# A change to a kernel

A Trainium2 kernel in Tile for eight cores. Each change is traced through the code before it is run; then its result is given, and at the end why.

## The inputs

From the reference program:

~~~python
D_MODEL = 1024
BATCH = 1
SEQ = 512
DEPTH = 1
N_HEADS = 8
HEAD_DIM = 64
ATTN_WIDTH = N_HEADS * HEAD_DIM
MOBA_BLOCK = 256
MOBA_TOPK = 3
Q_BLOCK = 128
POOL_WINDOWS = (2, 4, 8, 16)
N_POOL_GROUPS = 4
POOL_WIDTH = D_MODEL // 2
POOL_GROUP = POOL_WIDTH // N_POOL_GROUPS
N_BUCKETS = 32
MAX_DISTANCE = 128
D_FF = 2816
CONV_WIDTH = 3
N_BRANCHES = 2
ALPHA = (2.0 * DEPTH) ** 0.25
BETA = (8.0 * DEPTH) ** -0.25
LN_EPS = 1e-5
IN_COLS = 3 * ATTN_WIDTH + POOL_WIDTH + N_BRANCHES * D_MODEL
NEG = -1e30
kernel_name = "hybrid_moba_pool_gated_deepnorm"
_drawn_inputs = setup_float32
def setup_float32(seed: int = 0) -> dict:
    key = jax.random.key(0)
    ks = jax.random.split(key, 20)
    f32 = jnp.float32
    nrm = lambda k, shape, s: jax.random.normal(k, shape, f32) * s
    x = jax.random.normal(ks[0], (BATCH, SEQ, D_MODEL), f32)
    w_in = nrm(ks[1], (DEPTH, D_MODEL, IN_COLS), D_MODEL ** -0.5)
    col_scale = jnp.ones((IN_COLS,), f32).at[2 * ATTN_WIDTH:3 * ATTN_WIDTH].set(BETA)
    w_in = w_in * col_scale
    rel_bias = nrm(ks[2], (N_HEADS, N_BUCKETS), 0.5)
    w_pool_group = nrm(ks[3], (DEPTH, N_POOL_GROUPS, POOL_GROUP, POOL_GROUP), POOL_GROUP ** -0.5)
    pool_scale = 1.0 + nrm(ks[4], (DEPTH, POOL_WIDTH), 0.02)
    w_branch_attn = nrm(ks[5], (DEPTH, ATTN_WIDTH, D_MODEL), ATTN_WIDTH ** -0.5 * BETA)
    w_branch_pool = nrm(ks[6], (DEPTH, POOL_WIDTH, D_MODEL), POOL_WIDTH ** -0.5 * BETA)
    w_out = nrm(ks[7], (DEPTH, D_MODEL, D_MODEL), D_MODEL ** -0.5 * BETA)
    ln1_g = 1.0 + nrm(ks[8], (DEPTH, D_MODEL), 0.02)
    ln1_b = nrm(ks[9], (DEPTH, D_MODEL), 0.02)
    w_ffn_in = nrm(ks[10], (DEPTH, D_MODEL, 2 * D_FF), D_MODEL ** -0.5)
    conv_w = nrm(ks[11], (DEPTH, CONV_WIDTH, D_FF), CONV_WIDTH ** -0.5)
    conv_b = nrm(ks[12], (DEPTH, D_FF), 0.01)
    w_ffn_out = nrm(ks[13], (DEPTH, D_FF, D_MODEL), D_FF ** -0.5 * BETA)
    ln2_g = 1.0 + nrm(ks[14], (DEPTH, D_MODEL), 0.02)
    ln2_b = nrm(ks[15], (DEPTH, D_MODEL), 0.02)
    return {"x": x, "w_in": w_in, "rel_bias": rel_bias, "w_pool_group": w_pool_group,
            "pool_scale": pool_scale, "w_branch_attn": w_branch_attn, "w_branch_pool": w_branch_pool,
            "w_out": w_out, "ln1_g": ln1_g, "ln1_b": ln1_b, "w_ffn_in": w_ffn_in,
            "conv_w": conv_w, "conv_b": conv_b, "w_ffn_out": w_ffn_out,
            "ln2_g": ln2_g, "ln2_b": ln2_b}
def setup_float32(seed=0):
    import zlib
    import numpy as np
    out = dict(_drawn_inputs(seed))
    spreads = {}
    factors = {'rel_bias': 8.0,
     'pool_scale': 25.232,
     'w_branch_attn': 3.195,
     'ln1_g': 2.857,
     'ln1_b': 2.706,
     'conv_b': 22.808,
     'ln2_g': 8.253,
     'ln2_b': 8.231}
    for name, (base, spread) in spreads.items():
        noise = np.random.default_rng([zlib.crc32(name.encode()), seed]).standard_normal(out[name].shape)
        drawn = base * np.exp(spread * noise) if base else spread * noise
        out[name] = __import__('jax').numpy.asarray(drawn.astype(out[name].dtype))
    for name, factor in factors.items():
        out[name] = (out[name] * factor).astype(out[name].dtype)
    return out
def setup_inputs():
    return {k: jnp.asarray(v).astype(jnp.bfloat16) for k, v in setup_float32(0).items()}
~~~

## The kernel

This version passes the check below.

~~~python
import math
import ml_dtypes
import numpy as np
import concourse.bass as bass
from concourse import mybir
from concourse.libnrt import PhysicalAddress, logical_to_physical_core_id
from concourse.replica_groups import get_dma_mask_from_physical
BF = mybir.dt.bfloat16
F32 = mybir.dt.float32
ACT = mybir.ActivationFunctionType
ALU = mybir.AluOpType
AX = mybir.AxisListType
bf16 = ml_dtypes.bfloat16
S, D, H, HD = 512, 1024, 8, 64
FF = 2816
FC = FF // 8
NB = FC // 16
ALPHA = 2.0 ** 0.25
EPS = 1e-5
NF = 639
RA = 1.0 / ALPHA
def input_shard_spec():
    chip = ("core_a", "core_b", "hbm")
    return {"rel_bias": (chip, None), "w_branch_attn": (None, None, chip),
            "w_out": (None, None, "hbm"), "w_ffn_out": (None, None, chip)}
def _bucket_table():
    n = np.arange(0, 512)
    nf = np.maximum(n, 1).astype(np.float32)
    large = 16 + (np.log(nf / np.float32(16)) / np.float32(math.log(8.0)) * np.float32(16)).astype(np.int32)
    large = np.minimum(large, 31)
    return np.where(n < 16, n, large)
def _consts():
    eye = np.eye(128, dtype=np.float32)
    ident = np.concatenate([eye, eye[::-1]], axis=1).astype(bf16)
    bk = _bucket_table()
    oh = np.zeros((33, NF), np.float32)
    for i in range(NF):
        d = 511 - i
        if d < 0:
            oh[32, i] = 1
        else:
            oh[bk[d], i] = 1
    band = np.zeros((8, 128, 304), np.float32)
    k = np.arange(128)[:, None]
    j = np.arange(144)[None, :]
    for c in range(8):
        w = (2, 4, 8, 16)[c // 2]
        m = ((j - k >= 0) & (j - k < w)).astype(np.float32)
        dg = (j == k).astype(np.float32)
        first = m / np.minimum(j + 1, w) - dg
        fhi = first.astype(bf16).astype(np.float32)
        band[c, :, 0:144] = m / w - dg
        band[c, :, 144:288] = fhi
        band[c, :, 288:304] = (first - fhi)[:, :16]
    return ident, oh.astype(bf16), band.astype(bf16)
def kernel(tc, ins, outs):
    nc = tc.nc
    out = outs[0]
    ident_np, oneh_np, band_np = _consts()
    c_ident = nc.inline_tensor(ident_np, name="c_ident")
    c_oneh = nc.inline_tensor(oneh_np, name="c_oneh")
    c_band = nc.inline_tensor(band_np, name="c_band")
    x, w_in = ins["x"], ins["w_in"]
    PSUM = bass.MemoryType.PSUM
    with (
        nc.allow_non_contiguous_dma(reason="small loads"),
        tc.tile_pool(name="w", bufs=1) as wp,
        tc.tile_pool(name="ps", bufs=8, space=PSUM) as pp,
    ):
        ctr = [0]
        def T(shape, dt=BF, name=None):
            ctr[0] += 1
            nm = name or f"t{ctr[0]}"
            return wp.tile(list(shape), dt, name=nm, tag=nm)
        def PS(shape=(128, 512), dt=F32):
            ctr[0] += 1
            return pp.tile(list(shape), dt, name=f"ps{ctr[0]}", tag="ps")
        def after(load, ev):
            tc.add_manual_dep(load.ins, ev.ins.name,
                              mybir.DependencyInfo(mybir.DependencyClass.Sync, mybir.DependencyReason.DATA),
                              reason="keep the DMA queues free for the exchange")
        nt = (8, 8, 6)
        mm = nc.tensor.matmul
        pid = nc.sync.partition_id()
        pair, side = pid // 2, pid % 2
        vpid = nc.vector.partition_id()
        vpair = vpid // 2
        xs = [T([128, D], name=f"x{i}") for i in range(4)]
        ident = T([128, 256], name="ident")
        oneh = T([33, NF], name="oneh")
        rb = T([33, 1], name="rb")
        frow = T([1, NF + 1], name="frow")
        hank = T([128, 512], name="hank")
        wq = T([128, 8, 4, 64], name="wq")
        wg = T([128, 2, 8, 128], name="wg")
        band = T([128, 304], name="band")
        xo = T([128, 2, 256], name="xo")
        wpg = T([128, 4, 128], name="wpg")
        psc4 = T([4, 128], name="psc4")
        wbp = T([128, 4, 128], name="wbp")
        wba = T([128, 4, 128], name="wba")
        wo = T([128, 8, 512], name="wo")
        lnt = [T([128, 2, (256, 128)[i]], name=f"lnt{i}") for i in range(2)]
        cw4 = T([4, FC], name="cw4")
        wfi = T([128, 2, 8, FC], name="wfi")
        wfo = T([128, NB, 128], name="wfo")
        r_a = [T([128, 4, 256], name=f"r_a{i}") for i in range(2)]
        r_p = [T([128, 4, 256], name=f"r_p{i}") for i in range(2)]
        r_m = [T([128, 8, 64], name=f"r_m{i}") for i in range(2)]
        r_hh = [T([128, 2, 8, 2, 64], name=f"r_h{i}") for i in range(2)]
        r_h = [r_hh[k // 2][:, k % 2, :, :, :] for k in range(4)]
        r_g = [[T([128, n, 256], name=f"r_g{a}{i}") for i, n in enumerate(nt)] for a in range(2)]
        r_st = [T([128, 8, n, 6], F32, name=f"r_st{i}") for i, n in enumerate((2, 2, 1, 1, 1, 1))]
        r_fin = [T([128, 8, 128], name=f"r_fin{i}") for i in range(4)]
        shared = [*r_a, *r_p, *r_m, *r_hh, *r_g[0], *r_g[1], *r_st, *r_fin]
        eye = ident[:, 0:128]
        anti = ident[:, 128:256]
        with (
            tc.collective(replica_groups=[list(range(8))], shared_outs=[t[:] for t in shared], sems=22) as cc,
            tc.manual_schedule(),
        ):
            s_ap, s_m = [[cc.sems[0]] * 2, cc.sems[1:3]], cc.sems[3:5]
            s_st, s_fin, s_h = cc.sems[5:11], cc.sems[11:15], cc.sems[15:18]
            s_g = [[cc.sems[18]] * 3, cc.sems[19:22]]
            eps = T([128, 1], F32, name="eps")
            nc.gpsimd.memset(eps[:], EPS * RA * RA)
            wt = T([128, 512], name="wt")
            nc.vector.memset(wt[:], 0.0)
            nc.vector.memset(rb[:], -1e30)
            nc.vector.memset(frow[:, NF:], 0.0)
            pidx = T([1, 4], F32, name="pidx")
            nc.vector.memset(pidx[:, bass.ds(vpair, 1)], 0.0)
            nc.scalar.dma_start(out=ident[:], in_=c_ident[:, :])
            nc.scalar.dma_start(out=xs[1][:], in_=x[0, 128:256, :])
            nc.scalar.dma_start(out=rb[0:32, :], in_=ins["rel_bias"][0, :].unsqueeze(1))
            nc.scalar.dma_start(out=oneh[:], in_=c_oneh[:, :])
            nc.scalar.preload_act_table(ACT.Exp)
            chain = []
            def paced(ld):
                chain.append(ld)
                if len(chain) > depth[0]:
                    after(ld, chain[-1 - depth[0]])
                return ld
            depth = [4]
            def ldx(i):
                nc.sync.dma_start(out=xs[i][:], in_=x[0, i * 128:(i + 1) * 128, :])
            def ldq(t):
                nc.sync.dma_start(
                    out=wq[:, :, t, :],
                    in_=w_in[0, :, bass.ds(pid * 64 + t * 512, 64)].rearrange("(c p) n -> p c n", p=128))
            def ldg(t):
                nc.sync.dma_start(
                    out=wg[:, t, :, :],
                    in_=w_in[0, :, bass.ds(pid * 128 + 2048 + t * 1024, 128)].rearrange("(c p) n -> p c n", p=128))
            def ldo(c):
                paced(nc.sync.dma_start(
                    out=wo[:, 2 * c:2 * c + 2, :],
                    in_=ins["w_out"][0, c * 256:(c + 1) * 256, :].rearrange("(c p) n -> p c n", p=128)))
            def ldi(c2, s):
                paced(nc.sync.dma_start(
                    out=wfi[:, s, c2 * 2:(c2 + 1) * 2, :],
                    in_=ins["w_ffn_in"][0, c2 * 256:(c2 + 1) * 256, bass.ds(pid * FC + s * FF, FC)].rearrange("(c p) n -> p c n", p=128)))
            def ldln(i):
                nme = ("ln1_g", "ln1_b", "ln2_g", "ln2_b")[i]
                if i < 2:
                    src = ins[nme][0, bass.ds(side * 512, 512)].rearrange("(q n) -> q n", q=2).unsqueeze(1).to_broadcast([2, 64, 256])
                else:
                    src = ins[nme][0, bass.ds(pid * 128, 128)].unsqueeze(0).to_broadcast([128, 128])
                nc.sync.dma_start(out=lnt[i // 2][:, i % 2, :], in_=src)
            wfo_r = ins["w_ffn_out"][0].rearrange("(R f) n -> R f n", R=8)
            def ldwfo(t):
                src = wfo_r[:, 128 * t:128 * t + 16 * nt[t], :].rearrange("R (a b) n -> R a b n", a=16)
                paced(nc.sync.dma_start(out=wfo[:, 8 * t:8 * t + nt[t], :], in_=src.rearrange("R a b n -> R a (b n)")))
            warm_ps = PS()
            def warm(n):
                for _ in range(n):
                    mm(warm_ps[:], wt[:, 0:128], wt[:], start=True, stop=True)
            xT = [T([128, 8, 128], name=f"xT{i}") for i in range(4)]
            qT = T([128, S], name="qT")
            kT = T([128, S], name="kT")
            nc.gpsimd.memset(qT[64:128, :], 0.0)
            nc.gpsimd.memset(kT[64:128, :], 0.0)
            def xtr(i):
                for c0, c1, cp in ((0, 5, nc.vector.tensor_copy), (5, 8, nc.scalar.copy)):
                    ps = PS([128, c1 - c0, 128], BF)
                    for c in range(c0, c1):
                        nc.tensor.transpose(ps[:, c - c0, :], xs[i][:, c * 128:(c + 1) * 128], eye)
                    cp(xT[i][:, c0:c1, :], ps[:])
            def qk(i):
                sl = slice(i * 128, (i + 1) * 128)
                ps = PS([128, 128])
                for c in range(8):
                    mm(ps[:], wq[:, c, 0:2, :], xT[i][:, c, :], start=(c == 0), stop=(c == 7))
                nc.scalar.mul(qT[0:64, sl], ps[0:64, :], 0.125)
                nc.scalar.copy(kT[0:64, sl], ps[64:128, :])
            ldx(0)
            ldq(0)
            ldq(1)
            ldx(2)
            warm(6)
            xtr(0)
            xtr(1)
            ldx(3)
            ldq(2)
            ldq(3)
            for i, n, cp in ((0, 320, nc.vector.tensor_copy), (320, NF - 320, nc.scalar.copy)):
                ps = PS()
                mm(ps[0:1, 0:n], rb[:], oneh[:, i:i + n], start=True, stop=True)
                cp(frow[:, i:i + n], ps[0:1, 0:n])
            f1 = frow[:, 0:512]
            hv = [list(q) for q in f1.ap]
            nc.sync.dma_start(out=hank[:], in_=bass.AP(tensor=f1.tensor, offset=f1.offset, ap=[hv[0], [1, 128], [1, 512]]))
            ldg(0)
            nc.sync.dma_start(out=band[:], in_=c_band[bass.ds(pid, 1), :, :].rearrange("o p f -> (o p) f"))
            nc.sync.dma_start(out=psc4[:], in_=ins["pool_scale"][0, :].rearrange("(g d) -> g d", g=4))
            nc.sync.dma_start(out=cw4[0:3, :], in_=ins["conv_w"][0, :, bass.ds(pid * FC, FC)])
            ldg(1)
            nc.sync.dma_start(out=cw4[3:4, :], in_=ins["conv_b"][:, bass.ds(pid * FC, FC)])
            ldln(0)
            ldln(1)
            nc.sync.dma_start(out=wpg[:], in_=ins["w_pool_group"][0].rearrange("g c d -> (g c) d").rearrange("(p b) d -> p b d", b=4))
            nc.sync.dma_start(out=wbp[:], in_=ins["w_branch_pool"][0, :, bass.ds(pid * 128, 128)].rearrange("(g p) n -> p g n", p=128))
            nc.sync.dma_start(out=wba[:], in_=ins["w_branch_attn"][0].rearrange("(p b) n -> p b n", b=4))
            ldo(0)
            ldln(2)
            ldo(1)
            ldln(3)
            for q in range(2):
                nc.sync.dma_start(out=xo[q * 64:(q + 1) * 64, :, :],
                                  in_=x[0].rearrange("(a t) n -> t a n", a=2)[bass.ds(pair * 64, 64), :, bass.ds(side * 512 + q * 256, 256)])
            ldo(2)
            ldo(3)
            qk(0)
            qk(1)
            xtr(2)
            xtr(3)
            qk(2)
            qk(3)
            ev = {}
            sps, pt_ps, o_ps, d_ps, vp_ps, g_ps = {}, {}, {}, {}, {}, {}
            nm = T([128, 4], F32, name="nm")
            P = {i: T([128, 128 * (i + 1)], name=f"P{i}") for i in range(4)}
            den = T([128, 4], F32, name="den")
            rinv = T([128, 4], F32, name="rinv")
            diag = T([128, 4, 128], name="diag")
            PT = {i: T([128, i + 1, 128], name=f"PT{i}") for i in range(4)}
            vpn = [T([128, 2, 128], name=f"vpn{a}") for a in range(2)]
            v1 = [t[:, :, 0:64] for t in vpn]
            pn = [t[:, :, 64:128] for t in vpn]
            tg = {(br, a): T([128, 256], name=f"tg{br}{a}") for br in range(2) for a in range(2)}
            dT = [T([64, 256], name=f"dT{a}") for a in range(2)]
            aT = [T([64, 256], name=f"aT{a}") for a in range(2)]
            m0, m1 = ([T([128, 256], name=f"{nme}{a}") for a in range(2)] for nme in ("m0", "m1"))
            mx = [T([128, 8, 64], name=f"mx{a}") for a in range(2)]
            def twice(ap):
                return ap.rearrange("p (P s) -> p P s", P=4).unsqueeze(2).to_broadcast([ap.shape[0], 4, 2, 64])
            def vp(i):
                a = i // 2
                if a not in vp_ps:
                    vp_ps[a] = PS([128, 2, 128])
                for c in range(8):
                    mm(vp_ps[a][:, i % 2, :], xT[i][:, c, :], wq[:, c, 2:4, :], start=(c == 0), stop=(c == 7))
            def vp_out(a):
                (nc.vector.tensor_copy, nc.scalar.copy)[a](vpn[a][:], vp_ps[a][:])
            def score(i):
                n = 128 * (i + 1)
                ps = sps[i] = PS()
                mm(ps[:, 0:n], qT[:, i * 128:(i + 1) * 128], kT[:, 0:n], start=True, stop=False)
                mm(ps[:, 0:n], anti, hank[:, 384 - 128 * i:512], start=False, stop=True)
            def smax(i):
                smax_m(i)
                smax_e(i)
            def smax_m(i):
                n = 128 * (i + 1)
                nc.vector.tensor_reduce(nm[:, i:i + 1], sps[i][:, 0:n], axis=AX.X, op=ALU.max, negate=True)
            def smax_e(i):
                n = 128 * (i + 1)
                nc.scalar.activation(P[i][:], sps[i][:, 0:n], ACT.Exp, bias=nm[:, i:i + 1], accum_out=den[:, i:i + 1])
            def sdiag(i):
                nc.vector.reciprocal(rinv[:, i:i + 1], den[:, i:i + 1])
                nc.vector.tensor_scalar(diag[:, i, :], eye, rinv[:, i:i + 1], 0.5 * RA, op0=ALU.mult, op1=ALU.mult)
            def ptr(i):
                pt_ps[i] = [PS([128, min(4, i + 1), 128])] if i < 3 else [PS([128, 2, 128]), PS([128, 2, 128])]
                for k in range(i + 1):
                    ps = pt_ps[i][0][:, k, :] if i < 3 else pt_ps[i][k // 2][:, k % 2, :]
                    mm(ps, P[i][:, k * 128:(k + 1) * 128], diag[:, i, :], start=True, stop=True)
            def pv(i):
                a = i // 2
                if a not in o_ps:
                    o_ps[a] = PS([128, 256])
                for k in range(i + 1):
                    mm(o_ps[a][0:64, (i % 2) * 128:(i % 2 + 1) * 128], v1[k // 2][:, k % 2, :], PT[i][:, k, :],
                       start=(k == 0), stop=(k == i))
            def gate(br, a, c0=0, c1=8):
                if c0 == 0:
                    g_ps[br, a] = PS([128, 256])
                for c in range(c0, c1):
                    for i in range(2):
                        mm(g_ps[br, a][:, i * 128:(i + 1) * 128], wg[:, br, c, :], xT[2 * a + i][:, c, :],
                           start=(c == 0 and i == 0), stop=(c == 7 and i == 1), skip_group_check=True)
                if c1 == 8:
                    nc.scalar.activation(tg[br, a][:], g_ps[br, a][:], ACT.Tanh, scale=0.5)
            def send_a(a):
                ev["a", a] = (nc.vector.tensor_copy, nc.scalar.copy)[a](aT[a][:], o_ps[a][0:64, :])
                cc.remote_dma_broadcast_einops(r_a[a][:], aT[a][:], remote_sem=s_ap[a][0],
                                               repeat="R (a b) s -> S (R a) b s", sizes=dict(b=4))
            def diff(a):
                d_ps[a] = ps = PS([128, 256])
                if a == 0:
                    mm(ps[0:64, 0:144], pn[0][:, 0, :], band[:, 144:288], start=True, stop=False, skip_group_check=True)
                    mm(ps[0:64, 0:16], pn[0][:, 0, :], band[:, 288:304], start=False, stop=False, skip_group_check=True)
                else:
                    mm(ps[0:64, 0:144], pn[1][:, 0, :], band[:, 0:144], start=True, stop=False, skip_group_check=True)
                    mm(ps[0:64, 0:16], pn[0][:, 1, :], band[:, 128:144], start=False, stop=False, skip_group_check=True)
                mm(ps[0:64, 128:256], pn[a][:, 1, :], band[:, 0:128], start=False, stop=True, skip_group_check=True)
                ev["d", a] = nc.scalar.copy(dT[a][:], ps[0:64, :])
                cc.remote_dma_broadcast_einops(r_p[a][:], dT[a][:], remote_sem=s_ap[a][1],
                                               repeat="R (a b) s -> S (R a) b s", sizes=dict(b=4))
            def branch_pool(a):
                if a == 0:
                    cc.wait_inc(s_ap[0][0], 32, acquire=[r_p[0][:], r_a[0][:]])
                else:
                    cc.wait_inc(s_ap[1][1], 16, acquire=[r_p[1][:]])
                yp = PS([128, 256])
                for b in range(4):
                    mm(yp[:], wc[:, b, :], r_p[a][:, b, :], start=(b == 0), stop=(b == 3))
                nc.vector.scalar_tensor_tensor(m1[a][:], tg[1, a][:], 1.0, yp[:], op0=ALU.add, op1=ALU.mult)
            def branch_mm(a):
                if a == 1:
                    cc.wait_inc(s_ap[1][0], 16, acquire=[r_a[1][:]])
                ya = PS([128, 256])
                for b in range(4):
                    mm(ya[:], wba[:, b, :], r_a[a][:, b, :], start=(b == 0), stop=(b == 3))
                return ya
            def branch_att(a, ya):
                nc.vector.scalar_tensor_tensor(m0[a][:], tg[0, a][:], 1.0, ya[:], op0=ALU.add, op1=ALU.mult)
            def branch_mix(a):
                ev["m", a] = nc.vector.tensor_tensor(mx[a][:].rearrange("p (P d) s -> p P d s", d=2), twice(m0[a][:]), twice(m1[a][:]), op=ALU.add)
                cc.remote_dma_broadcast_einops(r_m[a][:], mx[a][:], remote_sem=s_m[a], rearrange="R p S s -> S p R s")
            vp(0)
            score(1)
            smax(1)
            score(0)
            smax(0)
            score(3)
            sdiag(1)
            sdiag(0)
            vp(1)
            vp_out(0)
            gate(0, 0, 0, 4)
            ptr(1)
            ptr(0)
            nc.vector.tensor_copy(PT[1][:], pt_ps[1][0][:])
            nc.vector.tensor_copy(PT[0][:], pt_ps[0][0][:])
            score(2)
            diff(0)
            pv(1)
            pv(0)
            send_a(0)
            smax_m(3)
            gate(0, 0, 4, 8)
            sc_ps = PS([128, 4, 4], BF)
            nc.tensor.transpose(sc_ps[:, 0, :], psc4[:], ident[0:4, 0:4])
            psc = T([128, 4], name="psc")
            nc.vector.tensor_copy(psc[:], sc_ps[:, 0, :])
            wt_ps = PS([128, 4, 128], BF)
            for b in range(4):
                nc.tensor.transpose(wt_ps[:, b, :], wpg[:, b, :], eye)
            wpT = T([128, 4, 128], name="wpT")
            nc.scalar.copy(wpT[:], wt_ps[:])
            smax_e(3)
            sw = T([128, 4, 128], name="sw")
            nc.vector.tensor_tensor(sw[:], wbp[:], psc[:].unsqueeze(2).to_broadcast([128, 4, 128]), op=ALU.mult)
            smax(2)
            gate(1, 0)
            wc_ps = PS([128, 4, 128])
            for b in range(4):
                for g in range(4):
                    mm(wc_ps[32 * g:32 * g + 32, b, :], wpT[:, b, 32 * g:32 * g + 32], sw[:, g, :],
                       start=True, stop=True, tile_position=(0, 32 * g), skip_group_check=True)
            wc = T([128, 4, 128], name="wc")
            nc.vector.tensor_scalar(wc[:], wc_ps[:], 0.5 * RA, None, op0=ALU.mult)
            sdiag(3)
            sdiag(2)
            vp(2)
            vp(3)
            vp_out(1)
            branch_pool(0)
            branch_att(0, branch_mm(0))
            branch_mix(0)
            ptr(3)
            nc.scalar.copy(PT[3][:, 2:4, :], pt_ps[3][1][:])
            nc.vector.tensor_copy(PT[3][:, 0:2, :], pt_ps[3][0][:])
            ptr(2)
            nc.vector.tensor_copy(PT[2][:], pt_ps[2][0][:])
            gate(0, 1)
            diff(1)
            pv(3)
            pv(2)
            send_a(1)
            def z_start(r, ws):
                z = PS([128, 256])
                for i, w in enumerate(ws):
                    mm(z[:], w, r, start=(i == 0), stop=False, skip_group_check=True)
                return z
            def z_add(z, lw, rw, last):
                for q in range(2):
                    mm(z[q * 64:(q + 1) * 64, :], lw, rw[:, q * 256:(q + 1) * 256],
                       start=False, stop=last, tile_position=(0, 64 * q), skip_group_check=True)
            class Norm:
                def __init__(self, z, ln, a):
                    self.z, self.ln, self.k = z, ln, 2 * ln + a
                    nme = f"l{ln}{a}"
                    self.m = T([128, 2], F32, name=nme + "m")
                    self.mu = self.m[:, 0:1]
                    self.st = T([128, 6], F32, name=nme + "st")
                    self.sd = T([128, 1], F32, name=nme + "sd")
                    self.rs = T([128, 1], F32, name=nme + "rs")
                    self.t = T([128, 256], name=nme + "t")
                    self.o = T([128, 256], name=nme + "o")
                def stats(self):
                    ev["st", self.k] = nc.vector.bn_stats(self.st[:], self.z[:])
                def share(self):
                    r = r_st[self.k]
                    for dst, src in ((r[:, :, 0, :], self.st[:]), (r[64:128, :, 1, :], self.st[0:64, :]), (r[0:64, :, 1, :], self.st[64:128, :])):
                        cc.remote_dma_broadcast_einops(dst, src, remote_sem=s_st[self.k], repeat="R p s -> S p R s")
                def gather(self):
                    cc.wait_inc(s_st[self.k], 48, acquire=[r_st[self.k][:]])
                def mean(self):
                    r = r_st[self.k][:].rearrange("p (P h) w s -> p P (h w s)", h=2)[:, bass.ds(vpair, 1), :]
                    nc.vector.bn_aggr(self.m[:], r.rearrange("p o (g s) -> p (o g) s", s=6))
                    nc.scalar.activation(self.sd[:], self.m[:, 1:2], ACT.Sqrt, bias=eps[:])
                def center(self):
                    nc.vector.scalar_tensor_tensor(self.t[:], self.z[:], self.mu, lnt[self.ln][:, 0, :], op0=ALU.subtract, op1=ALU.mult)
                def inv(self):
                    nc.vector.reciprocal(self.rs[:], self.sd[:])
                def scale(self, i, n):
                    sl = slice(i * n, (i + 1) * n)
                    nc.vector.scalar_tensor_tensor(self.o[:, sl], self.t[:, sl], self.rs[:], lnt[self.ln][:, 1, sl], op0=ALU.mult, op1=ALU.add)
            class RowNorm:
                def __init__(self, zs, js, k):
                    self.zs, self.js, self.k, n = zs, js, k, len(js)
                    nme = f"r{k}"
                    self.m = T([128, n, 2], F32, name=nme + "m")
                    self.st = T([128, n, 6], F32, name=nme + "st")
                    self.sd = T([128, n], F32, name=nme + "sd")
                    self.rs = T([128, n], F32, name=nme + "rs")
                    self.t = T([128, n, 128], name=nme + "t")
                    for i, j in enumerate(js):
                        o2[j] = T([128, 128], name=f"o2{j}")
                def stats(self):
                    for i, z in enumerate(self.zs):
                        nc.vector.bn_stats(self.st[:, i, :], z)
                def share(self):
                    cc.remote_dma_broadcast_einops(r_st[self.k][:], self.st[:], remote_sem=s_st[self.k], repeat="R p n s -> S p R n s")
                def mean(self):
                    cc.wait_inc(s_st[self.k], 16, acquire=[r_st[self.k][:]])
                    for i in range(len(self.js)):
                        nc.vector.bn_aggr(self.m[:, i, :], r_st[self.k][:, :, i, :])
                    nc.scalar.activation(self.sd[:], self.m[:, :, 1], ACT.Sqrt, bias=eps[:])
                def center(self):
                    for i, z in enumerate(self.zs):
                        nc.vector.scalar_tensor_tensor(self.t[:, i, :], z, self.m[:, i, 0:1], lnt[1][:, 0, :], op0=ALU.subtract, op1=ALU.mult)
                    nc.vector.reciprocal(self.rs[:], self.sd[:])
                def scale(self):
                    for i, j in enumerate(self.js):
                        nc.vector.scalar_tensor_tensor(o2[j][:], self.t[:, i, :], self.rs[:, i:i + 1], lnt[1][:, 1, :], op0=ALU.mult, op1=ALU.add)
            o2 = {}
            hres = [T([128, 256], name=f"hres{a}") for a in range(2)]
            def residual(a):
                src = r_hh[a][:].rearrange("p i (P h) q s -> p i h q P s", h=2)
                src = src[:, bass.ds(vpid % 2, 1), bass.ds(vpid // 4, 1), bass.ds(vpid // 2 % 2, 1), :, :]
                nc.vector.tensor_copy(hres[a][:].rearrange("p (P s) -> p P s", P=4), src.rearrange("p i h q P s -> p (i h q P) s"))
            def z2_start(z, a, i):
                mm(z, hres[a][:, i * 128:(i + 1) * 128], eye, start=True, stop=False, skip_group_check=True)
            z1 = [z_start(xo[:, 0, :], [eye])]
            def project(a):
                cc.wait_inc(s_m[a], 16, acquire=[r_m[a][:]])
                for c in range(8):
                    z_add(z1[a], r_m[a][:, c, :], wo[:, c, :], c == 7)
            A = Norm(z1[0], 0, 0)
            def hsend(a, i):
                hps = PS([128, 128], BF)
                nc.tensor.transpose(hps[:], h1[a][:, i * 128:(i + 1) * 128], eye)
                hT = T([128, 2, 64], name=f"hT{a}{i}")
                ev["h", a, i] = (nc.scalar.copy, nc.vector.tensor_copy)[a](hT[:].rearrange("p q r -> p (q r)"), hps[:])
                k = a * 2 + i
                cc.remote_dma_broadcast_einops(r_h[k][:], hT[:], remote_sem=s_h[min(k, 2)], repeat="R p q s -> S p R q s")
            fps, cv, tail, ge, gT = {}, {}, {}, {}, {}
            def ffn_in(a, s, t, i):
                n = nt[t] * 16
                if (a, s, t) not in fps:
                    fps[a, s, t] = PS([128, 256])
                r = r_h[2 * a + i][:].rearrange("p (P h) q s -> p h q P s", h=2)
                for h in range(2):
                    for q in range(2):
                        mm(fps[a, s, t][0:n, :], wfi[:, s, 4 * h + 2 * q + i, 128 * t:128 * t + n], r[:, h, q, :, :],
                           start=(i == 0 and h == 0 and q == 0), stop=(i == 1 and h == 1 and q == 1))
            def conv(a, t):
                n = nt[t] * 16
                ps = fps[a, 0, t]
                c = cv[a, t] = T([128, 256], F32, name=f"cv{a}{t}")
                nc.scalar.activation(c[0:n, :], ps[0:n, :], ACT.Identity, bias=cw[0:n, t, 3:4], scale=cw[0:n, t, 2:3])
                if a == 0:
                    tail[t] = T([128, 2], F32, name=f"tail{t}")
                    nc.vector.tensor_copy(tail[t][0:n, :], ps[0:n, 254:256])
                def tap(k, d):
                    nc.vector.scalar_tensor_tensor(c[0:n, d:], ps[0:n, 0:256 - d], cw[0:n, t, k:k + 1], c[0:n, d:], op0=ALU.mult, op1=ALU.add)
                    if a == 1:
                        nc.vector.scalar_tensor_tensor(c[0:n, 0:d], tail[t][0:n, 2 - d:2], cw[0:n, t, k:k + 1], c[0:n, 0:d], op0=ALU.mult, op1=ALU.add)
                tap(1, 1)
                tap(0, 2)
            def gelu(a, t):
                n = nt[t] * 16
                ge[a, t] = T([128, 256], BF, name=f"ge{a}{t}")
                nc.scalar.activation(ge[a, t][0:n, :], cv[a, t][0:n, :], ACT.Gelu)
            def glu(a, t):
                n = nt[t] * 16
                g = gT[a, t] = T([n, 256], BF, name=f"gT{a}{t}")
                nc.vector.scalar_tensor_tensor(g[:], fps[a, 1, t][0:n, :], RA, ge[a, t][0:n, :], op0=ALU.mult, op1=ALU.mult)
                cc.remote_dma_broadcast_einops(r_g[a][t][:], g[:], remote_sem=s_g[a][t],
                                               repeat="R (a b) s -> S (R a) b s", sizes=dict(a=16))
            project(0)
            A.stats()
            A.share()
            gate(1, 1)
            gates = {(0, 0): ev["m", 0], (0, 2): ev["d", 1], (0, 3): ev["st", 0]}
            for s in range(2):
                for c2 in range(4):
                    if (s, c2) < (1, 3):
                        ldi(c2, s)
                        if (s, c2) in gates:
                            after(chain[-1], gates[s, c2])
            nc.scalar.preload_act_table(ACT.Sqrt)
            nc.scalar.preload_act_table(ACT.Sqrt)
            branch_pool(1)
            ya = branch_mm(1)
            A.gather()
            A.mean()
            branch_att(1, ya)
            A.center()
            z1.append(z_start(xo[:, 1, :], [eye]))
            B = Norm(z1[1], 0, 1)
            h1 = [A.o, B.o]
            cw_ps = PS([128, 3, 4], BF)
            cw = T([128, 3, 4], F32, name="cw")
            for t in range(3):
                nc.tensor.transpose(cw_ps[0:16 * nt[t], t, :], cw4[:, 128 * t:128 * t + 16 * nt[t]], ident[0:4, 0:4])
            branch_mix(1)
            ldi(3, 1)
            after(chain[-1], ev["m", 1])
            A.inv()
            warm(4)
            A.scale(0, 128)
            A.scale(1, 128)
            nc.vector.tensor_copy(cw[:, 0:2, :], cw_ps[:, 0:2, :])
            nc.vector.tensor_copy(cw[0:96, 2, :], cw_ps[0:96, 2, :])
            hsend(0, 0)
            hsend(0, 1)
            project(1)
            B.stats()
            for k in range(2):
                cc.wait_inc(s_h[k], 16, acquire=[r_h[k][:]])
            ffn_in(0, 0, 0, 0)
            B.share()
            for t in range(3):
                ldwfo(t)
                after(chain[-1], (ev["h", 0, 1], ev["st", 1])[min(t, 1)])
            ffn_in(0, 0, 1, 0)
            ffn_in(0, 0, 2, 0)
            ffn_in(0, 0, 0, 1)
            B.gather()
            B.mean()
            B.center()
            B.inv()
            B.scale(0, 128)
            B.scale(1, 128)
            nc.scalar.preload_act_table(ACT.Gelu)
            ffn_in(0, 0, 1, 1)
            ffn_in(0, 0, 2, 1)
            hsend(1, 0)
            hsend(1, 1)
            ffn_in(0, 1, 0, 0)
            ffn_in(0, 1, 0, 1)
            cc.wait_inc(s_h[2], 32, acquire=[r_h[k][:] for k in range(2, 4)])
            for t in range(3):
                conv(0, t)
            gelu(0, 0)
            glu(0, 0)
            for t in range(1, 3):
                gelu(0, t)
                for i in range(2):
                    ffn_in(0, 1, t, i)
                glu(0, t)
            residual(0)
            for i in range(2):
                ffn_in(1, 0, 0, i)
            conv(1, 0)
            for i in range(2):
                ffn_in(1, 0, 1, i)
            conv(1, 1)
            gelu(1, 0)
            for i in range(2):
                ffn_in(1, 1, 0, i)
            glu(1, 0)
            for i in range(2):
                ffn_in(1, 0, 2, i)
            conv(1, 2)
            gelu(1, 1)
            for i in range(2):
                ffn_in(1, 1, 1, i)
            glu(1, 1)
            gelu(1, 2)
            nc.scalar.preload_act_table(ACT.Sqrt)
            for i in range(2):
                ffn_in(1, 1, 2, i)
            glu(1, 2)
            residual(1)
            def ffn_out(z, a, i, t):
                if i == 0:
                    if a == 1:
                        cc.wait_inc(s_g[1][t], 16, acquire=[r_g[1][t][:]])
                    elif t == 0:
                        cc.wait_inc(s_g[0][0], 48, acquire=[r[:] for r in r_g[0]])
                for b in range(nt[t]):
                    mm(z, r_g[a][t][:, b, i * 128:(i + 1) * 128], wfo[:, 8 * t + b, :],
                       start=False, stop=(t == 2 and b == nt[2] - 1), skip_group_check=True)
            def deliver(j):
                cc.remote_dma_broadcast_einops(r_fin[j][:], o2[j][:], remote_sem=s_fin[j], repeat="R p f -> S p R f")
                cc.wait_inc(s_fin[j], 16, acquire=[r_fin[j][:]])
                nc.sync.dma_start(out=out[0, 128 * j:128 * (j + 1), :], in_=r_fin[j][:].rearrange("p R f -> p (R f)"))
            def deliver_direct(js):
                for arm in tc.SwitchCoreId([mybir.EngineType.Pool, mybir.EngineType.SP]):
                    rank = arm.logical % 8
                    chip = arm.logical - rank
                    dst = logical_to_physical_core_id(chip)
                    pa = PhysicalAddress.from_phys(dst)
                    for j in js:
                        cc.remote_dma(r_fin[j][:, rank, :], o2[j][:],
                                      remote_sem=s_fin[j], pid=pa.pnc, routing_id=pa.rid,
                                      dma_engine_mask=get_dma_mask_from_physical(arm.pa.phys, dst))
                    if rank == 0:
                        inc = sum(bin(get_dma_mask_from_physical(logical_to_physical_core_id(chip + r), dst)).count("1") for r in range(8))
                        for j in js:
                            cc.wait_inc(s_fin[j], inc, acquire=[r_fin[j][:]])
                            nc.sync.dma_start(out=out[0, 128 * j:128 * (j + 1), :], in_=r_fin[j][:].rearrange("p R f -> p (R f)"))
            def finish(n):
                n.center()
                n.scale()
            N = []
            for j in range(4):
                z = PS([128, 128])[:]
                z2_start(z, j // 2, j % 2)
                for t in range(3):
                    ffn_out(z, j // 2, j % 2, t)
                if j > 0:
                    N[j - 1].mean()
                N.append(RowNorm([z], (j,), 2 + j))
                N[j].stats()
                N[j].share()
                if j > 0:
                    finish(N[j - 1])
                    if j < 3:
                        deliver(j - 1)
            N[3].mean()
            finish(N[3])
            deliver_direct((2, 3))
~~~

## The check

Each version is built for the chip and then run in the instruction-level simulator with its race detector on. The run must end, and the outputs must be finite and agree with the reference within bounds. A version can fail by a data race, a semaphore race, a deadlock, NaN or inf, wrong values, a read of memory that it has not written, or a refusal by the build. The simulator fills memory that was never written with NaN and refuses most reads of bytes that still belong to an earlier tile. Tile gives a tile its slot at its first write; tiles of one tag take their slots in the order in which the code first writes them, while other ready work may be reordered; a deadlock over slots is found when the kernel is built. The race detector takes semaphore waits and drains, with what follows from them, as order. Queue order serves between TensorE's matmuls and transposes, except in the row-tile case below; on another engine it does not order a compute instruction's write after an earlier compute instruction's read, whatever the distance. It also counts as data races, when nothing orders them, two engines on one PSUM bank and 32-partition quadrant, reads included; two matmuls from different row tiles of one tiling mode into one bank and quadrant; and two Pool instructions in which different Q7 cores both read or both write the same 16 partitions, the cores being counted from each operand's start partition. A wait on an engine's compute instruction covers its earlier compute instructions. Most reads of SBUF or PSUM bytes last written under another tensor's name are refused, padding included.

## Change 1, to the kernel above

~~~diff
--- before.py
+++ after.py
@@ -429,11 +429,11 @@
                 def mean(self):
                     r = r_st[self.k][:].rearrange("p (P h) w s -> p P (h w s)", h=2)[:, bass.ds(vpair, 1), :]
                     nc.vector.bn_aggr(self.m[:], r.rearrange("p o (g s) -> p (o g) s", s=6))
-                    nc.scalar.activation(self.sd[:], self.m[:, 1:2], ACT.Sqrt, bias=eps[:])
+                    nc.gpsimd.tensor_scalar(self.rs[:], self.m[:, 1:2], EPS * RA * RA, -0.5, op0=ALU.add, op1=ALU.pow)
                 def center(self):
                     nc.vector.scalar_tensor_tensor(self.t[:], self.z[:], self.mu, lnt[self.ln][:, 0, :], op0=ALU.subtract, op1=ALU.mult)
                 def inv(self):
-                    nc.vector.reciprocal(self.rs[:], self.sd[:])
+                    pass
                 def scale(self, i, n):
                     sl = slice(i * n, (i + 1) * n)
                     nc.vector.scalar_tensor_tensor(self.o[:, sl], self.t[:, sl], self.rs[:], lnt[self.ln][:, 1, sl], op0=ALU.mult, op1=ALU.add)
@@ -457,11 +457,11 @@
                     cc.wait_inc(s_st[self.k], 16, acquire=[r_st[self.k][:]])
                     for i in range(len(self.js)):
                         nc.vector.bn_aggr(self.m[:, i, :], r_st[self.k][:, :, i, :])
-                    nc.scalar.activation(self.sd[:], self.m[:, :, 1], ACT.Sqrt, bias=eps[:])
+                    nc.gpsimd.tensor_scalar(self.rs[:], self.m[:, :, 1], EPS * RA * RA, -0.5, op0=ALU.add, op1=ALU.pow)
                 def center(self):
                     for i, z in enumerate(self.zs):
                         nc.vector.scalar_tensor_tensor(self.t[:, i, :], z, self.m[:, i, 0:1], lnt[1][:, 0, :], op0=ALU.subtract, op1=ALU.mult)
-                    nc.vector.reciprocal(self.rs[:], self.sd[:])
+                    pass
                 def scale(self):
                     for i, j in enumerate(self.js):
                         nc.vector.scalar_tensor_tensor(o2[j][:], self.t[:, i, :], self.rs[:, i:i + 1], lnt[1][:, 1, :], op0=ALU.mult, op1=ALU.add)
~~~

### Trace

1. Hunks in order.
 - Hunk 1, `Norm.mean`: the ScalarE `Sqrt` into `sd` becomes a GpSimd `tensor_scalar` (add, then pow) from `m[:, 1:2]` into `rs`, [128,1] F32.
 - Hunk 2, `Norm.inv`: the VectorE reciprocal from `sd` into `rs` is dropped for `pass`.
 - Hunk 3, `RowNorm.mean`: the same swap, from `m[:, :, 1]` into `rs[:]`, [128,n].
 - Hunk 4, `RowNorm.center`: the reciprocal is dropped.
 - No PSUM bank, `cc` semaphore, pool tag or tile shape is altered.

2. Values. Old: `sd = sqrt(var + EPS*RA*RA)` through `bias=eps[:]`, where `nc.gpsimd.memset(eps[:], EPS * RA * RA)`, then 1/sd. New: `(var + EPS*RA*RA)` raised to -0.5. The constant is 1e-5/1.41421 = 7.07e-6 both times. op0 is add with the first scalar and op1 is pow with the second, so the base is var plus epsilon and the exponent is -0.5. Swapped operands would show as pow(var, eps), but the argument order rules that out. The variance from `bn_aggr` is not negative beyond rounding, and the addend is positive, so no zero or negative base arises. Values agree with the old path to fp32 rounding, if anything nearer the truth than the table's sqrt.

3. Operand legality. Is any GpSimd operand in PSUM? `self.m` and `self.rs` come from `T(...)`, pool `wp`, which is SBUF. The Trainium skill states that GpSimd cannot touch PSUM; `z` is in PSUM, but it is still read only by VectorE in `bn_stats` and `center`. Shapes: `m[:, 1:2]` is [128,1] against `rs` [128,1]. In `RowNorm`, each call has `js=(j,)`, so n = 1, `m` is [128,1,2], and `m[:, :, 1]` is [128,1] against `rs` [128,1]. All are F32 and start at partition 0. Whether the builder accepts `ALU.pow` on this engine is not shown in the printed lines; the Trainium skill does not say. This remains a residual risk only.

4. Who writes `rs` before its first read? In A: `A.gather()`, `A.mean()` (the new write), `A.center()`, `A.inv()` (empty), then `A.scale(0, 128)` reads `self.rs[:]`. B keeps the order mean, center, inv, scale. For rows, j=1 runs `N[0].mean()` and then `finish(N[0])`, which is center then scale; j=2 and j=3 follow alike, and `N[3].mean(); finish(N[3])` ends it. Every read follows a write of the same tile. `sd` is now neither written nor read, so no stale byte is read through it. `eps` is written but no longer read.

5. Ordering. VectorE writes `m` by `bn_aggr`, Pool reads it, Pool writes `rs`, VectorE reads `rs`. These are tracked cross-engine tile dependencies, and the context generates the semaphores, just as it did for VectorE to ScalarE to VectorE. `center` reads `m[:, 0:1]` while Pool may read `m[:, 1:2]`: two reads of SBUF, no conflict. Each `Norm` and `RowNorm` has its own names (`l00rs`, `l01rs`, `r2rs` to `r5rs`), so no tile is rewritten and no write-after-read appears.

6. Pool against Pool. Could different Q7 cores touch the same 16 partitions? The six new instructions all start at partition 0 over 128 partitions, so core k serves 16k to 16k+15 on each operand. Their inputs are written by VectorE, none by an earlier Pool instruction.

7. Can Pool now block in a cycle? The printed `deliver_direct` names `EngineType.Pool` for remote sends; which engine issues the broadcasts is not printed, so take Pool as the worst case. For A, Pool would stop at the new op until `bn_aggr`, which needs `s_st[0]` at 48. Each core's `A.share()` stands before `A.mean()`, and it depends on `project(0)`, whose `s_m[0]` sends are earlier still. Later sends (`branch_mix(1)`, `hsend`) come behind the wait but nothing before it needs them. For B, `B.share()` precedes `B.mean()`, with `hsend(1, 0)` after. For rows, at j=1 `N[0].share()` was issued in the previous trip, and `N[0].mean()` precedes `N[1].share()`; `N[0].mean()` needs only `s_st[2]` at 16. In the last trip, `N[3].share()` precedes `N[3].mean()`, which precedes `deliver_direct`. Every wait points backwards in one program order common to all cores, so no cycle forms.

8. Activation tables. The `Sqrt` preloads remain without a `Sqrt` user. Later `Identity`, copies and `Gelu` have their own path: `preload_act_table(ACT.Gelu)` still precedes `gelu`. The last `Tanh`, in `gate(1, 1)`, comes before the first Sqrt preload.

9. Remote side. The `wait_inc` calls with `acquire=[r_st...]` are untouched, and `r_st` is still read only by VectorE `bn_aggr`. No count changes.

10. Weighing: no fault was found. The riskiest new access is Pool's write of `rs` ahead of VectorE's read in `scale`; it is closed by the tracked dependency on `self.rs[:]`. What remains open is acceptance of pow and of the never-written `sd` tiles by the build. The forecast is a pass.

Verdict before the run: it passes the check (chance of passing: 88 in 100).

### Result

The version was refused by the build.

~~~text
AssertionError: tensor_scalar on nc.gpsimd: op0=add and op1=pow must each be one of bypass, add, subtract, mult, max, min, is_equal, is_gt, is_ge, is_le, is_lt, the Pool engine's TENSOR_SCALAR op set (neuron-cc: NCC_IXCG966 "Instruction engine check failed (Pool)"; a bit-vector op pair is a Vector-engine-only form there, NCC_IBIR766). not_equal and the bit-vector ops run on nc.vector.tensor_scalar; divide, pow, mod and abs_max on neither engine's tensor_scalar
~~~

## Trying a fix

The build stops at `nc.gpsimd.tensor_scalar` because `op1=pow` lies outside the Pool set; its `op0=add` is inside. Hunks 1 and 3 write the same pair, in `Norm.mean` and `RowNorm.mean`. Steps 3 and 10 left this acceptance open. The message also bars pow from VectorE's `tensor_scalar`, so changing the engine cannot cure it. This repair is to supply `(var + EPS*RA*RA)` to the power -0.5 without pow and without returning to ScalarE's `Sqrt`. Newton's step `y*(1.5 - 0.5*v*y*y)` needs only add and mult on Pool. The seed `1/(1.5 + v/6)`, whose division VectorE's reciprocal does, never exceeds `1/sqrt(v)`, since `(3 + v/3)/2 >= sqrt(v)`; the steps therefore rise towards the root. Both places take one helper.

~~~diff
--- before.py
+++ after.py
@@ -408,4 +408,15 @@
                     mm(z[q * 64:(q + 1) * 64, :], lw, rw[:, q * 256:(q + 1) * 256],
                        start=False, stop=last, tile_position=(0, 64 * q), skip_group_check=True)
+            def rsqrt(y, w, var):
+                a = T([128, 1], F32)
+                b = T([128, 1], F32)
+                nc.gpsimd.tensor_scalar(w, var, EPS * RA * RA, 0.5, op0=ALU.add, op1=ALU.mult)
+                nc.gpsimd.tensor_scalar(a[:], w, 1.0 / 3.0, 1.5, op0=ALU.mult, op1=ALU.add)
+                nc.vector.reciprocal(y, a[:])
+                for _ in range(6):
+                    nc.gpsimd.tensor_tensor(a[:], y, y, op=ALU.mult)
+                    nc.gpsimd.tensor_tensor(b[:], a[:], w, op=ALU.mult)
+                    nc.gpsimd.tensor_scalar(a[:], b[:], -1.0, 1.5, op0=ALU.mult, op1=ALU.add)
+                    nc.gpsimd.tensor_tensor(y, y, a[:], op=ALU.mult)
             class Norm:
                 def __init__(self, z, ln, a):
@@ -430,5 +441,5 @@
                     r = r_st[self.k][:].rearrange("p (P h) w s -> p P (h w s)", h=2)[:, bass.ds(vpair, 1), :]
                     nc.vector.bn_aggr(self.m[:], r.rearrange("p o (g s) -> p (o g) s", s=6))
-                    nc.gpsimd.tensor_scalar(self.rs[:], self.m[:, 1:2], EPS * RA * RA, -0.5, op0=ALU.add, op1=ALU.pow)
+                    rsqrt(self.rs[:], self.sd[:], self.m[:, 1:2])
                 def center(self):
                     nc.vector.scalar_tensor_tensor(self.t[:], self.z[:], self.mu, lnt[self.ln][:, 0, :], op0=ALU.subtract, op1=ALU.mult)
@@ -458,5 +469,5 @@
                     for i in range(len(self.js)):
                         nc.vector.bn_aggr(self.m[:, i, :], r_st[self.k][:, :, i, :])
-                    nc.gpsimd.tensor_scalar(self.rs[:], self.m[:, :, 1], EPS * RA * RA, -0.5, op0=ALU.add, op1=ALU.pow)
+                    rsqrt(self.rs[:], self.sd[:], self.m[:, :, 1])
                 def center(self):
                     for i, z in enumerate(self.zs):
~~~

Only add and mult reach Pool. For variances from about 0.3 to 200 the seed is at least roughly 0.35 of the root's inverse, and six steps bring it close to fp32 rounding. The chain orders its own rewrites of `a`, `b` and `y` by tile dependencies on the same partitions. New risks are a Pool form that the build refuses, variances far outside that range, and twelve small tiles in SBUF. All three look small. Chance of passing: 87 in 100.

The patched version passed the check.

The run confirms that the build takes Pool's add and mult forms and that the values stay within bounds; the patched version was not run on a chip. The patch cures the fault at both places. It gives up the single Pool instruction: each call now makes 26 Pool instructions and brings back one VectorE reciprocal. Accuracy over the forecast's whole variance range was not tested.

## Why change 1 failed

The rule comes from the message: both ops of a `tensor_scalar` on `nc.gpsimd` must be in Pool's op set, and the check is made while the instruction is built, before any order or value matters. Before the change nothing asked for pow: a ScalarE `Sqrt` with `bias=eps[:]` and a VectorE `reciprocal` formed the same quantity.

On a chip. The build refuses this version, so no program exists and nothing reaches a chip.

The trace in hindsight. Step 3 went wrong. It verified memory, shape, dtype and start partition, then met the deciding question and left it as "a residual risk only": whether the builder accepts `ALU.pow` on this engine. The forecast of 88 treated an unknown as nearly closed. The printed code gave a warning: every `tensor_scalar` in the passing kernel is on `nc.vector` with `ALU.mult`, and the only Pool compute instructions there are memsets. No printed line vouched for pow, or for any Pool arithmetic op. The exact op set is shown only by the message.

Step 2's agreement "to fp32 rounding" was too strong: the Trainium skill's page on ScalarE's activation tables gives the table's square root a measured error of up to 58 units in the last place over [1,2). Its "nearer the truth than the table's sqrt" was not run, since no pow was built. Steps 4 to 9 found no further fault, and the refusal left their dynamic claims unrun for this version. The patched version keeps Pool's work between `bn_aggr` and `scale`, and it passed without a race or a deadlock, which agrees with the tracked dependencies of step 5 and the order of step 7. It does not test step 6's claim that no Pool instruction feeds another, since the helper's Pool instructions read one another's results. Step 10's never-written `sd` tiles were a doubt, not a shown fault; the patched version writes and reads them as `w`, so its run does not settle that doubt.

To carry over. When a change moves arithmetic to `nc.gpsimd.tensor_scalar`, check each of `op0` and `op1` against Pool's op set before tracing order or values. Pow is in neither Pool's nor VectorE's `tensor_scalar`.
